# A change to a kernel

A Trainium2 kernel in Tile. Each change is traced through the code before it is run; then its result is given, and at the end why.

## The inputs

From the reference program:

~~~python
D_MODEL = 1024
BATCH = 1
SEQ = 512
DEPTH = 1
NORM_EPS = 1e-6
PLE_DIM = 256
RW_HEADS = 8
RW_HEAD_DIM = 64
RW_WIDTH = RW_HEADS * RW_HEAD_DIM
RW_DECAY_LORA = 64
RW_ICLR_LORA = 64
RW_GATE_LORA = 128
RW_GN_EPS = 64e-5
RW_COLS = 3 * RW_WIDTH + 2 * RW_DECAY_LORA + 2 * RW_ICLR_LORA + RW_GATE_LORA
MLA_HEADS = 8
MLA_NOPE_DIM = 64
MLA_ROPE_DIM = 32
MLA_V_DIM = 64
MLA_QK_DIM = MLA_NOPE_DIM + MLA_ROPE_DIM
MLA_Q_RANK = 256
MLA_KV_RANK = 128
MLA_COLS = MLA_Q_RANK + MLA_KV_RANK + MLA_ROPE_DIM
MLA_WIDTH = MLA_HEADS * MLA_V_DIM
ROPE_THETA = 10000.0
Q_BLOCK = 128
N_BRANCHES = 2
GATE_COLS = N_BRANCHES * D_MODEL
IN_COLS = RW_COLS + MLA_COLS + GATE_COLS
PEER_HEADS = 8
PEER_N_KEYS = 128
PEER_N_EXPERTS = PEER_N_KEYS * PEER_N_KEYS
PEER_TOPK = 16
PEER_QUERY_DIM = 256
PEER_HALF = PEER_QUERY_DIM // 2
TOKEN_BLOCK = 128
kernel_name = 'hybrid_rwkv7_mla_peer_block'
~~~

The reference program's inputs, by name, type and shape:

~~~text
x: float32 [1, 512, 1024]
p: float32 [1, 1, 512, 256]
positions: int32 [1, 512]
g_mix: float32 [1, 1024]
w_in: float32 [1, 1024, 4384]
rw_mu: float32 [1, 1920]
rw_w0: float32 [1, 2, 512]
rw_w2: float32 [1, 2, 64, 512]
rw_a0: float32 [1, 2, 512]
rw_a2: float32 [1, 2, 64, 512]
rw_g2: float32 [1, 128, 512]
rw_k_k: float32 [1, 512]
rw_k_a: float32 [1, 512]
rw_r_k: float32 [1, 512]
rw_gn_w: float32 [1, 512]
rw_gn_b: float32 [1, 512]
mla_g_qa: float32 [1, 256]
mla_w_qup: float32 [1, 256, 768]
mla_g_kva: float32 [1, 128]
mla_w_kvup: float32 [1, 128, 1024]
w_br_rwkv: float32 [1, 512, 1024]
w_br_mla: float32 [1, 512, 1024]
w_out: float32 [1, 1024, 1024]
g_ffn: float32 [1, 1024]
peer_w_q: float32 [1, 1024, 2048]
peer_sub_keys: float32 [1, 8, 2, 128, 128]
peer_u: float32 [1, 16384, 1024]
peer_v: float32 [1, 16384, 1024]
g_ple: float32 [1, 1024]
w_ple_gate: float32 [1, 1024, 1024]
w_ple_proj: float32 [1, 256, 1024]
g_final: float32 [1024]
~~~

## The kernel

This version passes the check below. Parts that the changes do not touch are left out, as marked.

~~~python
import contextlib
import itertools
import math
import numpy as np
import concourse.bass as bass
import concourse.tile as tile
from concourse import mybir
import concourse._compat as _compat
def _quiet(msg, *args, **kwargs):
    pass
_compat.warn_once_per_call_stack = _quiet
_compat.log.warn_once_per_call_stack = _quiet
F32 = mybir.dt.float32
F32R = mybir.dt.float32r
F16 = mybir.dt.float16
I32 = mybir.dt.int32
U32 = mybir.dt.uint32
AF = mybir.ActivationFunctionType
OP = mybir.AluOpType
AX = mybir.AxisListType
PSUM = bass.MemoryType.PSUM
DRAM = bass.MemoryType.DRAM
T, D = 512, 1024
NEXP = 16384
C0 = math.exp(-0.5)
_VEC = [("g_mix", 8), ("mu", 15), ("w0", 8), ("a0", 8), ("k_k", 4), ("k_a", 4), ("r_k", 4),
# ... lines 27 to 31 left out
NVEC = _o
def host_layout(x, p, positions, g_mix, w_in, rw_mu, rw_w0, rw_w2, rw_a0, rw_a2, rw_g2,
# ... lines 34 to 37 left out
    A = {}
# ... lines 39 to 48 left out
    vec = {"g_mix": cols(g_mix[0]), "mu": cols(rw_mu[0]), "w0": cols(rw_w0[0].reshape(-1)),
# ... lines 50 to 52 left out
           "inv": np.tile(inv, 8)[:, None]}
# ... lines 54 to 80 left out
def drive(main, fill, first=contextlib.nullcontext):
    while True:
        with first():
            need = next(main, None)
        if need is None:
            break
        while need > 0:
            got = next(fill, None)
            if got is None:
                break
            need -= got
def phase1(nc, tc, A, dbg):
    s = K()
    pool = tc.alloc_tile_pool
# ... lines 95 to 97 left out
    vec = const.tile([128, NVEC], F32, name="vec")
    nc.sync.dma_start(vec, A["vecs"])
    s.V = V = lambda n, i: vec[:, VOFF[n] + i:VOFF[n] + i + 1]
    def wload(src, pl=None, row=False):
        own = pl is s.E or pl is s.PL
        raw = (pl if own else s.W).tile([128, 8, 128], F32, name="wraw", bufs={s.E: RAWB, s.PL: 1}[pl] if own else 3)
        nc.sync.dma_start(raw, src)
        s.nw += 1
        pl = pl or (s.WX if s.WX and s.nw % 3 == 0 else s.W)
        hi = pl.tile([128, 8, 128], F32R, name="whi", **(dict(tag="row", bufs=ROWS) if row else {}))
        lo = pl.tile([128, 8, 128], F32R, name="wlo", **(dict(tag="row", bufs=ROWS) if row else {}))
        nc.scalar.activation(hi, raw, AF.Copy)
        nc.vector.tensor_sub(lo, raw, hi.bitcast(F32))
        return hi, lo
    s.wload = wload
    def mm3(out, hi, lo, xh, xl, ks):
        n = len(ks)
        for i, (kw, kx) in enumerate(ks):
            nc.tensor.matmul(out, hi[:, kw], xh[:, kx], start=(i == 0), stop=False)
            nc.tensor.matmul(out, hi[:, kw], xl[:, kx], start=False, stop=False)
            nc.tensor.matmul(out, lo[:, kw], xh[:, kx], start=False, stop=(i == n - 1))
    s.mm3 = mm3
    def split(hi, lo, src):
        nc.scalar.activation(hi, src, AF.Copy)
        nc.vector.tensor_sub(lo, src, hi.bitcast(F32))
    s.split = split
    ones = const.tile([128, 128], F32, name="ones")
    nc.vector.memset(ones, 1.0)
    it = const.tile([128, 128], I32, name="it")
    nc.gpsimd.iota(it, pattern=[[1, 128]], base=0, channel_multiplier=-1)
    itf = const.tile([128, 128], F32, name="itf")
    nc.vector.tensor_copy(itf, it)
    s.ident = ident = const.tile([128, 128], F32, name="ident")
    nc.vector.tensor_scalar(ident, itf, 0.0, None, op0=OP.is_equal)
    mask = const.tile([128, 2, 64], F32, name="mask")
# ... lines 133 to 136 left out
    head2 = const.tile([128, 2], F32, name="head2")
    same = const.tile([128, 128], F32, name="same")
# ... lines 139 to 144 left out
    same64 = const.tile([128, 128], F32, name="same64")
    nc.vector.tensor_scalar(same64, same, 1.0 / 64, None, op0=OP.mult)
    pp = pool(name="pp", bufs=2, space=PSUM)
    ppc = pool(name="ppc", bufs=3, space=PSUM, side="right")
    def mm_tile(shape=(128, 512), tag="mm"):
        return (ppc if tag in "cu" else pp).tile(list(shape), F32, name=tag, tag=tag, bufs=1 if tag == "u" else None)
    s.mm_tile = mm_tile
    def col_sums(ps, sq, ind, first, last):
        for tb in range(4):
            nc.tensor.matmul(ps[:, tb], sq[:, tb * 128:tb * 128 + 128], ind, start=first and tb == 0,
                             stop=last and tb == 3)
    def rsqrt(dst, src, scale, eps, pl, tag):
        sh = list(src.shape)
        m = pl.tile(sh, F32, name=tag + "m", tag=tag + "m", bufs=2)
        nc.vector.tensor_scalar(m, src, scale, eps, op0=OP.mult, op1=OP.add)
        (troot if tag in SQT else root)(dst, m, pl, tag)
    def root(dst, m, pl, tag):
        sh = list(m.shape)
        i = pl.tile(sh, I32, name=tag + "i", tag=tag + "i", bufs=2)
        t = pl.tile(sh, F32, name=tag + "t", tag=tag + "t", bufs=2)
        nc.vector.tensor_scalar(i, m.bitcast(I32), 1, None, op0=OP.logical_shift_right)
        nc.vector.tensor_scalar(dst.bitcast(I32), i, -1.0, float(0x5f375a00), op0=OP.mult, op1=OP.add)
        for _ in range(3):
            nc.vector.scalar_tensor_tensor(t, dst, -0.5, dst, op0=OP.mult, op1=OP.mult)
            nc.vector.tensor_mul(t, t, m)
            nc.vector.scalar_tensor_tensor(dst, t, 1.5, dst, op0=OP.add, op1=OP.mult)
    s.root = root
    def troot(dst, m, pl, tag):
        t = pl.tile(list(m.shape), F32, name=tag + "t", tag=tag + "t", bufs=2)
        nc.scalar.activation(dst, m, AF.Sqrt)
        nc.vector.reciprocal(dst, dst)
        nc.vector.scalar_tensor_tensor(t, dst, -0.5, dst, op0=OP.mult, op1=OP.mult)
        nc.vector.tensor_mul(t, t, m)
        nc.vector.scalar_tensor_tensor(dst, t, 1.5, dst, op0=OP.add, op1=OP.mult)
    s.rsqrt = rsqrt
    def spread(ps, r, k, pl=None, tag="spr"):
        if k > 1:
            w = pl.tile([128, 4, k, 128 // k], F32, name="spr", tag=tag)
            nc.vector.tensor_copy(w, r[:, :, :, None].to_broadcast([128, 4, k, 128 // k]))
        for tb in range(4):
            lhs = r[:, tb].to_broadcast([128, 128]) if k == 1 else w[:, tb].rearrange("p k c -> p (k c)")
            nc.tensor.matmul(ps[:, tb * 128:tb * 128 + 128], lhs, ident, start=True, stop=True)
    s.BIG = XN = pool(name="xn", bufs=1, side="right")
    xh = XN.tile([128, 8, T], F32R, name="xh")
    xl = XN.tile([128, 8, T], F32R, name="xl")
    def norm_sum(ps, x, c, pl):
        sq = pl.tile([128, T], F32, name="sq")
        nc.scalar.activation(sq, x, AF.Square)
        col_sums(ps, sq, ones[:, 0:1], c == 0, c == 7)
    def norm_split(ps, src, gname, h, l, pl, keep=None):
        r = pl.tile([128, 4, 1], F32, name="rs")
        rsqrt(r, ps, 1.0 / D, 1e-6, pl, "ns")
        pr = s.nm_tile() if keep else mm_tile()
        spread(pr, r, 1)
        for c in range(8):
            xn = pl.tile([128, T], F32, name="xnt")
            nc.vector.scalar_tensor_tensor(xn, src[:, c], V(gname, c), pr, op0=OP.mult, op1=OP.mult)
            split(h[:, c], l[:, c], xn)
            if keep:
                keep(c, xn)
    s.norm_split = norm_split
    X0 = pool(name="x0", bufs=2)
    xT = X0.tile([128, 8, T], F32, name="xT", bufs=1)
    for c in range(8):
        nc.sync.dma_start(xT[:, c], A["xT"][:, c])
    ps = mm_tile((128, 4, 1))
    for c in range(8):
# ... lines 212 to 214 left out
    def uchunk(oc, tag="mm"):
        hi, lo = wload(A["w_in"][oc])
        ps = mm_tile(tag=tag)
        mm3(ps, hi, lo, xh, xl, [(k, k) for k in range(8)])
        return ps
    UNS = 5200
    s.gdram = gdram = pool(name="gd", bufs=1, space=DRAM)
    gates_d = gdram.tile([16, 128, T], F32, name="gates_d")
    pk_d = gdram.tile([16, 128, 2048], F32, name="pk_d")
    v_d = gdram.tile([128, 8, 8, 64], F32, name="v_d")
    x_d = gdram.tile([128, 2, 32, 32], F32, name="x_d")
    xt_d = gdram.tile([128, 32, 32], F32, name="xt_d")
    MU = pool(name="mu", bufs=2)
    cqn = MU.tile([128, 3, T], F32, name="cqn", bufs=1)
    krs = MU.tile([64, T], F32, name="krs", bufs=1)
    R = pool(name="rw", bufs=1)
    WC = R.tile([128, 2, 4, 8], F32, name="wc")
    bonus = R.tile([128, 4, T], F32, name="bonus")
    lg = R.tile([128, T], F32, name="lg")
    U = R.tile([128, 2, 32, 32], F32, name="U", tag="Oa")
    RO = pool(name="ro", bufs=1)
    cosT = RO.tile([128, T], F32, name="cosT")
    sinT = RO.tile([128, T], F32, name="sinT")
    krt = RO.tile([128, T], F32, name="krt")
    def prep():
        P = pool(name="prep", bufs=2)
        lw = P.tile([128, T], F32, name="lw", bufs=1)
        la = P.tile([128, T], F32, name="la", bufs=1)
        omu = P.tile([128, 15], F32, name="omu", bufs=1)
        hmu = P.tile([128, 15], F32, name="hmu", bufs=1)
# ... lines 245 to 247 left out
        oka = P.tile([128, 4], F32, name="oka", bufs=1)
        nc.vector.tensor_scalar(oka, vec[:, VOFF["k_a"]:VOFF["k_a"] + 4], -1.0, 1.0, op0=OP.mult, op1=OP.add)
        w2 = P.tile([128, 512], F32, name="w2", bufs=1)
        nc.gpsimd.dma_start(w2, A["w2"])
        a2 = P.tile([128, 512], F32, name="a2", bufs=1)
        nc.gpsimd.dma_start(a2, A["a2"])
        upad = [P.tile([128, T + 2], F32, name=f"upad{i}", bufs=1) for i in range(2)]
        for u in upad:
# ... lines 256 to 258 left out
        def shifted(oc, dst):
            ps = uchunk(oc)
            u = upad[cnt[0] % 2]
            cnt[0] += 1
            nc.scalar.activation(u[:, 1:T + 1], ps, AF.Copy, scale=hmu[:, oc:oc + 1])
            t = P.tile([128, T], F32, name="sht")
            nc.vector.tensor_add(t, u[:, 0:T], u[:, 2:T + 2])
            nc.vector.scalar_tensor_tensor(dst, ps, omu[:, oc:oc + 1], t, op0=OP.mult, op1=OP.add)
        reset = P.tile([128, 8, 64], F32, name="reset", bufs=1)
# ... lines 268 to 271 left out
        B = {}
        def new(name, key, shape=(128, T), bufs=2):
            B[key] = P.tile(list(shape), F32, name=name, bufs=bufs)
            return B[key]
        def u_k(c):
            kS = new("kS", ("k", c))
            kk = new("kk", ("kk", c))
            shifted(4 + c, kS)
            nc.scalar.mul(kk, kS, V("k_k", c))
            sq = P.tile([128, T], F32, name="sht")
            nc.scalar.activation(sq, kk, AF.Square)
            B["sq", c] = sq
        def k_norm(c):
            kk = B["kk", c]
            ps = mm_tile((128, 4, 2), tag="c")
            col_sums(ps, B["sq", c], head2, True, True)
            n2 = P.tile([128, 4, 2], F32, name="n2")
            rn = P.tile([128, 4, 2], F32, name="rn")
            nc.vector.tensor_scalar(n2, ps, 1e-24, None, op0=OP.max)
            (troot if "kn" in SQT else root)(rn, n2, P, "kn")
            pr = mm_tile(tag="c")
            spread(pr, rn, 2, P)
            nc.vector.tensor_mul(kk, kk, pr)
        def u_r(c):
            shifted(c, new("rS", ("r", c)))
        def u_v(c):
            shifted(8 + c, new("vS", ("v", c)))
        def w_a(c, d):
# ... lines 300 to 302 left out
            sg = P.tile([128, T], F32, name="sg", bufs=1)
# ... lines 304 to 308 left out
            L = P.tile([128, T], F32, name="L", bufs=1)
            nc.vector.tensor_tensor_scan(L, reset.rearrange("p c t -> p (c t)"), sg, 0.0, op0=OP.mult, op1=OP.add)
            E = new("E", ("E", c, d), (128, 8, 65))
# ... lines 312 to 316 left out
        def abkr(c, d):
            bi, ki = (0, 1) if d == 0 else (1, 0)
            BK = new("bk", ("bk", c, d), (128, 8, 2, 64))
            AR = new("ar", ("ar", c, d), (128, 8, 2, 64))
# ... lines 321 to 323 left out
            nb = P.tile([128, T], F32, name="nb", bufs=1)
# ... lines 325 to 327 left out
            kd = P.tile([128, T], F32, name="kd", bufs=1)
            nc.vector.tensor_mul(kd, a, kS)
            nc.vector.tensor_mul(BK[:, :, ki], ch(rev(kd, d)), ch(Ei))
            if d == 0:
                nc.gpsimd.tensor_copy(bonus[:, c], kd)
            else:
                nc.vector.tensor_add(bonus[:, c], bonus[:, c], kd)
            for q in range(2):
                o = 1024 + (c * 2 + q) * 128
                nc.gpsimd.dma_start(pk_d[::2, d * 64:d * 64 + 64, o:o + 128].rearrange("k p t -> p k t"),
                                    AR[q * 64:q * 64 + 64].rearrange("p c a t -> p c (a t)"))
        def gram(c, d):
            AR = B["ar", c, d]
            BKf = B["bk", c, d].rearrange("p c a t -> p c (a t)")
            for half in range(2):
                gm = P.tile([128, 4, 2, 2, 64], F32, name="gm", bufs=3)
                for q in range(2):
# ... lines 345 to 350 left out
                    nc.vector.tensor_mul(gm[:, :, :, q], ps.rearrange("p i (a t) -> p i a t", a=2),
                                         mask[:, None].to_broadcast([128, 4, 2, 64]))
                o = (d * 4 + c) * 128
                nc.gpsimd.dma_start(pk_d[half * 8:half * 8 + 8, :, o:o + 128].rearrange("k s t -> s k t"),
                                    gm.rearrange("p c a q t -> p (c a) (q t)"))
            for q in range(2):
                for b in range(2):
                    r0, p0 = d * 64 + b * 32, d * 64 + (2 * c + q) * 8
                    o = (d * 4 + c) * 128 + q * 64 + b * 32
                    nc.sync.dma_start(U[p0:p0 + 8, b], pk_d[::2, r0:r0 + 32, o:o + 32])
            nc.vector.tensor_mul(BKf, BKf, WC[:, d, c, :, None].to_broadcast([128, 8, 128]))
        def bkt_(c, d):
            BKf = B["bk", c, d].rearrange("p c a t -> p c (a t)")
            bkt = P.tile([128, 8, 128], F32, name="bkt", bufs=1)
            for half in range(2):
                pt = mm_tile((128, 4, 128), tag="c")
                for i in range(4):
                    nc.tensor.transpose(pt[:, i], BKf[:, half * 4 + i], ident)
                nc.scalar.activation(bkt[:, half * 4:half * 4 + 4], pt, AF.Copy)
            o = 1024 + (d * 4 + c) * 128
            nc.gpsimd.dma_start(pk_d[1::2, :, o:o + 128].rearrange("k s t -> s k t"), bkt)
        def v_t(c):
            vS = B["v", c]
            vRS = P.tile([128, 8, 2, 64], F32, name="vRS", bufs=1)
            nc.vector.tensor_copy(vRS[:, :, 0], vS[:, ::-1].rearrange("p (c t) -> p c t", t=64))
            nc.gpsimd.tensor_copy(vRS[:, :, 1], vS.rearrange("p (c t) -> p c t", t=64))
            vtok = P.tile([128, 8, 128], F32, name="vtok", bufs=1)
            for half in range(2):
                pv = mm_tile((128, 4, 128), tag="c")
                for i in range(4):
                    cc = half * 4 + i
                    nc.tensor.transpose(pv[:, i], vRS[:, cc].rearrange("p a t -> p (a t)"), ident)
                nc.scalar.activation(vtok[:, half * 4:half * 4 + 4], pv, AF.Copy)
            nc.gpsimd.dma_start(v_d[:, :, 2 * c:2 * c + 2], vtok.rearrange("p c (h v) -> p c h v", h=2))
            t = P.tile([128, T], F32, name="sht")
            nc.vector.scalar_tensor_tensor(t, B["r", c], V("r_k", c), bonus[:, c], op0=OP.mult, op1=OP.mult)
# ... lines 387 to 420 left out
            bkt_(3, d)
        v_t(3)
        if dbg:
            nc.sync.dma_start(dbg["bonus"], bonus)
        P.release()
    def inverse():
        X = CH.tile([128, 2, 32, 32], F32, name="X", tag="pkQ")
        tmp = CH.tile([128, 2, 256], F32, name="xtmp", tag="sw", bufs=1)
        nc.vector.memset(X[:, 0], 0.0)
        nc.gpsimd.memset(X[:, 1], 0.0)
        nc.vector.memset(X.rearrange("p b r c -> p b (r c)")[:, :, ::33], 1.0)
        for k in range(31, 0, -1):
            w = 32 - k
            t = tmp[:, :, 0:k * w].rearrange("p b (r c) -> p b r c", r=k)
            nc.vector.tensor_mul(t, U[:, :, 0:k, k:k + 1].to_broadcast([128, 2, k, w]),
                                 X[:, :, k:k + 1, k:].to_broadcast([128, 2, k, w]))
            nc.vector.tensor_add(X[:, :, 0:k, k:], X[:, :, 0:k, k:], t)
        XTt = CH.tile([128, 32, 32], F32, name="XTt", tag="yv")
        nc.vector.tensor_copy(XTt, X[:, 0].rearrange("p r c -> p c r"))
        nc.gpsimd.dma_start(x_d, X)
        nc.gpsimd.dma_start(xt_d, XTt)
    def others():
        pss = None
        for i in range(3):
            ps = uchunk(15 + i, "s")
            nc.vector.tensor_copy(cqn[:, i], ps)
            yield UNS
        pss = mm_tile((128, 2, 4, 1), "c")
        for i in range(3):
            sq = MU.tile([128, T], F32, name="gt")
            nc.scalar.activation(sq, cqn[:, i], AF.Square, scale=1.0 / 16 if i < 2 else 1.0 / math.sqrt(128.0))
            col_sums(pss[:, i // 2], sq, ones[:, 0:1], i == 0, i == 2)
        rs = MU.tile([128, 2, 4, 1], F32, name="rs")
        rsqrt(rs, pss, 1.0, 1e-6, MU, "mr")
        ps = uchunk(18, "s")
        nc.scalar.activation(krs, ps[0:64], AF.Copy)
        yield UNS
        for j in range(2):
            pr = mm_tile(tag="s")
            spread(pr, rs[:, j], 1)
            for i in ((0, 1), (2,))[j]:
                nc.vector.scalar_tensor_tensor(cqn[:, i], cqn[:, i], V("g_qa", i) if i < 2 else V("g_kva", 0), pr,
                                               op0=OP.mult, op1=OP.mult)
        posi = MU.tile([128, T], I32, name="posi", tag="gt")
        nc.sync.dma_start(posi, A["pos"].to_broadcast([128, T]))
        ang = cosT
        nc.vector.tensor_copy(ang, posi)
        nc.vector.tensor_scalar(ang, ang, V("inv", 0), None, op0=OP.mult)
        nn = MU.tile([128, T], F32, name="nn", tag="gt")
        nc.vector.tensor_scalar(nn, ang, 1.0 / (2 * math.pi), 12582912.0, op0=OP.mult, op1=OP.add)
        nc.vector.tensor_scalar(nn, nn, -12582912.0, None, op0=OP.add)
        c1 = 6.28125
        c2 = float(np.float32(math.floor((2 * math.pi - c1) * 2 ** 22) / 2 ** 22))
        c3 = float(np.float32(2 * math.pi - c1 - c2))
        for cst in (c1, c2, c3):
            nc.vector.scalar_tensor_tensor(ang, nn, -cst, ang, op0=OP.mult, op1=OP.add)
        nc.vector.tensor_scalar(ang, ang, math.pi, -math.pi, op0=OP.min, op1=OP.max)
        nc.scalar.activation(sinT, ang, AF.Sin)
        nc.scalar.activation(nn, ang, AF.Abs)
        nc.vector.tensor_scalar(nn, nn, -1.0, math.pi / 2, op0=OP.mult, op1=OP.add)
        nc.scalar.activation(cosT, nn, AF.Sin)
        sgn = RO.tile([128, 1], F32, name="sgn")
        pid = RO.tile([128, 1], I32, name="pid")
        nc.gpsimd.iota(pid, pattern=[[0, 1]], base=0, channel_multiplier=1)
        nc.vector.tensor_scalar(pid, pid, 16, None, op0=OP.bitwise_and)
        nc.vector.tensor_copy(sgn, pid)
        nc.vector.tensor_scalar(sgn, sgn, 1.0 / 8, -1.0, op0=OP.mult, op1=OP.add)
        nc.vector.tensor_scalar(sinT, sinT, sgn, None, op0=OP.mult)
        kr2 = MU.tile([128, T], F32, name="kr2", tag="gt")
        nc.vector.tensor_mul(krt[64:96], krs[0:32], cosT[64:96])
        nc.vector.tensor_mul(kr2[64:96], krs[32:64], sinT[64:96])
        nc.vector.tensor_add(krt[64:96], krt[64:96], kr2[64:96])
    def gates(i0, i1):
        for i in range(i0, i1):
            ps = uchunk(19 + i, "u")
            gt = MU.tile([128, T], F32, name="gt")
            nc.scalar.activation(gt, ps, AF.Sigmoid)
            nc.sync.dma_start(gates_d[i], gt)
            yield UNS
    def gate(i, tag, n):
        hi, lo = wload(A["w_in"][19 + i])
        yield
        ps = mm_tile(tag=tag)
        for m in range(24):
            k, j = divmod(m, 3)
            nc.tensor.matmul(ps, (hi, hi, lo)[j][:, k], (xh, xl, xh)[j][:, k], start=(m == 0), stop=(m == 23))
            if m % n == n - 1 and m < 23:
                yield
        gt = MU.tile([128, T], F32, name="gt")
        nc.scalar.activation(gt, ps, AF.Sigmoid)
        nc.sync.dma_start(gates_d[i], gt)
    YM = pool(name="ym", bufs=1, side="right")
    ymla = YM.tile([128, 4, T], F32, name="ymla")
    oth = itertools.chain(others(), gates(0, NG))
    drive(prep(), oth)
    for _ in oth:
        pass
    CH = pool(name="ch", bufs=2)
    M = pool(name="mla", bufs=2, side="right")
    def chain():
        xtv = xt_d.rearrange("(d h c) r k -> d h c r k", d=2, h=8)
        xv = x_d.rearrange("(d h c) b r k -> d c b r h k", d=2, h=8)
        XS = [CH.tile([128, 8, 64], F32, name=f"Xs{i}", bufs=1) for i in range(2)]
        for x in XS:
            nc.gpsimd.memset(x, 0.0)
        S = CH.tile([128, 8, 64], F32, name="S")
        nc.vector.memset(S, 0.0)
        wc = CH.tile([128, 4, 2, 8], F32, name="wcd", bufs=1)
# ... lines 529 to 532 left out
        L = {}
        def load_p(cc):
            p = CH.tile([128, 2048], F32, name="pkP")
            nc.sync.dma_start(p, pk_d[2 * cc])
            L["ga", cc] = p[:, 0:1024].rearrange("p (d h t) -> p d h t", d=2, h=8)
            L["ar", cc] = p[:, 1024:2048].rearrange("p (h a t) -> p h a t", h=8, a=2)
        def load_q(cc):
            p = CH.tile([128, 2048], F32, name="pkQ")
            nc.sync.dma_start(p, pk_d[2 * cc + 1])
            L["gr", cc] = p[:, 0:1024].rearrange("p (d h t) -> p d h t", d=2, h=8)
            L["bk", cc] = p[:, 1024:2048].rearrange("p (d c t) -> p d c t", d=2, c=4)
        def load_v(cc):
            yv = L["yv", cc] = CH.tile([128, 2, 8, 64], F32, name="yv")
            nc.gpsimd.dma_start(yv[64:128, 0], v_d[64:128, cc])
            nc.gpsimd.dma_start(yv[0:64, 1], v_d[0:64, cc])
        def load_x(cc):
            Xt = L["xt", cc] = CH.tile([128, 8, 32], F32, name="Xt")
            for d in range(2):
                nc.gpsimd.dma_start(Xt[d * 64:d * 64 + 32], xtv[d, :, cc].rearrange("h r k -> r h k"))
                for b in range(2):
                    r0 = d * 64 + b * 32
                    nc.sync.dma_start(XS[cc % 2][r0:r0 + 32, :, b * 32:b * 32 + 32], xv[d, cc, b])
        def pre1(cc):
            ga, Xt, yv = L["ga", cc], L["xt", cc], L["yv", cc]
# ... lines 557 to 561 left out
            ax = L["ax", cc] = CH.tile([128, 8, 32], F32, name="ax")
# ... lines 563 to 568 left out
            zv = L["zv", cc] = CH.tile([128, 8, 64], F32, name="zv")
            nc.scalar.activation(zv, pzv, AF.Copy)
            return m
        def pre2(cc):
            ax = L["ax", cc]
            px = mm_tile((128, 8, 32), tag="c")
            Xs = XS[cc % 2]
            for h in range(8):
                for o in (0, 64):
                    m = nc.tensor.matmul(px[o:o + 32, h], ax[o + 32:o + 64, h], Xs[o + 32:o + 64, h, 32:64],
                                         start=True, stop=True)
            for o in (0, 64):
                nc.vector.tensor_copy(Xs[o:o + 32, :, 32:64], px[o:o + 32])
            return m
        gs = itertools.chain.from_iterable(gate(i, "u", NP) for i in range(16 - CG, 16))
        def piece(m, n=1):
            for _ in range(n):
                with tc.issue_after(m.ins):
                    next(gs, None)
# ... lines 588 to 597 left out
        for cc in range(8):
# ... lines 599 to 602 left out
            else:
# ... lines 604 to 607 left out
                z = CH.tile([128, 8, 64], F32, name="z")
# ... lines 609 to 620 left out
            nc.vector.tensor_copy(yv[0:64, 0], py[0:64])
            nc.scalar.activation(yv[64:128, 1], py[64:128], AF.Copy)
            if cc < 6:
                load_x(cc + 2)
            if cc < 7:
                sw = CH.tile([128, 8, 64], F32, name="sw", bufs=1)
                nc.vector.tensor_mul(sw, S, wc[:, :, cc:cc + 1].to_broadcast([128, 8, 64]))
                m = pre1(cc + 1)
            piece(m, PB_)
            yield YB
            if cc < 7:
# ... lines 632 to 637 left out
                Sn = CH.tile([128, 8, 64], F32, name="S")
                nc.vector.tensor_add(Sn, sw, pn)
            for h in range(8):
                for d in range(2):
                    o = d * 64
                    m = nc.tensor.matmul(po[o:o + 64, h], yv[:, d, h], g[:, d, h], start=(cc == 0 and h == 0), stop=(h == 7))
            for d in range(2):
                t0 = cc * 64 if d == 0 else (7 - cc) * 64
                for q in range(2):
                    o = Oa[q * 64:q * 64 + 64, :, t0:t0 + 64]
                    src = po[d * 64:d * 64 + 64, q::2, :] if d == 0 else po[d * 64:d * 64 + 64, q::2, ::-1]
                    if cc < 4:
                        nc.scalar.activation(o, src, AF.Copy)
                    else:
                        nc.vector.tensor_add(o, o, src)
            if cc < 7:
                m = pre2(cc + 1)
                S = Sn
# ... lines 656 to 660 left out
        for _ in gs:
            pass
        if dbg:
            nc.sync.dma_start(dbg["oa"], Oa)
        g2 = CH.tile([128, 512], F32, name="g2", tag="sw", bufs=1)
        nc.gpsimd.dma_start(g2, A["g2"])
        yield 2000
        for c in range(4):
# ... lines 669 to 671 left out
            sq = CH.tile([128, T], F32, name="gsq", tag="zv")
# ... lines 673 to 677 left out
            for c in (c - 1, c):
                ps = mm_tile((128, 4, 2), tag="c")
                col_sums(ps, L["sq", c], head2, True, True)
                rstd = CH.tile([128, 4, 2], F32, name="rstd")
                rsqrt(rstd, ps, 1.0 / 64, 64e-5, CH, "gn")
                L["r", c] = rstd
            yield 2500
            for c in (c - 1, c):
                pr = mm_tile(tag="c")
                spread(pr, L["r", c], 2, CH, "z")
                nc.vector.scalar_tensor_tensor(Oa[:, c], Oa[:, c], V("gn_w", c), pr, op0=OP.mult, op1=OP.mult)
                nc.vector.scalar_tensor_tensor(Oa[:, c], Oa[:, c], V("gn_b", c), bonus[:, c], op0=OP.add, op1=OP.add)
                pg = mm_tile(tag="c")
                nc.tensor.matmul(pg, g2[:, c * 128:c * 128 + 128], lg, start=True, stop=True)
                nc.vector.tensor_mul(Oa[:, c], Oa[:, c], pg)
        if dbg:
            nc.sync.dma_start(dbg["yrw"], Oa)
    def attn():
        wkv = M.tile([128, 2, 512], F32, name="wkv", bufs=1)
        nc.sync.dma_start(wkv, A["wkv"])
        vt = M.tile([128, 4, 512], F32, name="vt", bufs=1)
        for kb in range(4):
            ps = mm_tile(tag="mm")
            nc.tensor.matmul(ps, cqn[:, 2, kb * 128:kb * 128 + 128], wkv[:, 1], start=True, stop=True)
            nc.vector.tensor_copy(vt[:, kb], ps)
            yield 860
        YT = {}
        sc_ = 96.0 ** -0.5
        QK, EU = {}, {}
        def proj(h):
            wq = M.tile([128, 2, 128], F32, name="wq")
            nc.sync.dma_start(wq, A["wqup"][:, :, h * 128:h * 128 + 128])
            pq = mm_tile(tag="mm")
            for k in range(2):
                nc.tensor.matmul(pq, wq[:, k], cqn[:, k], start=(k == 0), stop=(k == 1))
            qh = M.tile([128, T], F32, name="qh")
            kh = M.tile([128, T], F32, name="kh")
            rt = M.tile([128, T], F32, name="rt", bufs=1)
            nc.scalar.activation(qh[0:64], pq[0:64], AF.Copy)
            nc.vector.tensor_mul(qh[64:96], pq[64:96], cosT[64:96])
            nc.vector.tensor_mul(rt[64:96], pq[96:128], sinT[96:128])
            nc.vector.tensor_add(qh[64:96], qh[64:96], rt[64:96])
            pk = mm_tile(tag="mm")
            nc.tensor.matmul(pk[0:64], wkv[:, 0, h * 64:h * 64 + 64], cqn[:, 2], start=True, stop=True)
            nc.scalar.activation(kh[0:64], pk[0:64], AF.Copy)
            nc.gpsimd.tensor_copy(kh[64:96], krt[64:96])
            QK[h] = qh, kh
        def score(n):
            h, qb = divmod(n, 4)
            qh, kh = QK[h]
            ps = mm_tile(tag="s")
            nc.tensor.matmul(ps, qh[0:96, qb * 128:qb * 128 + 128], kh[0:96], start=True, stop=True)
            mx = M.tile([128, 4], F32, name="mx", bufs=6)
            nc.vector.tensor_reduce(mx[:, 0:1], ps, axis=AX.X, op=OP.max)
            nc.vector.tensor_scalar(mx[:, 1:2], mx[:, 0:1], -sc_, None, op0=OP.mult)
            e = M.tile([128, T], F32, name="e", bufs=EB)
            nc.scalar.activation(e, ps, AF.Exp, scale=sc_, bias=mx[:, 1:2], accum_out=mx[:, 2:3])
            nc.vector.reciprocal(mx[:, 3:4], mx[:, 2:3])
            EU[n] = e, mx
        def trans(n):
            e, mx = EU[n]
            pt = mm_tile((128, 4, 128), tag="mm")
            for kb in range(4):
                nc.tensor.transpose(pt[:, kb], e[:, kb * 128:kb * 128 + 128], ident)
            eT = M.tile([128, 4, 128], F32, name="eT", bufs=EB)
            if n % 2:
                nc.scalar.activation(eT, pt, AF.Copy)
            else:
                nc.vector.tensor_copy(eT, pt)
            EU[n] = eT, mx
        def pv(n):
            h, qb = divmod(n, 4)
            eT, mx = EU[n]
            po = mm_tile((128, 64), tag="mm")
            for kb in range(4):
                nc.tensor.matmul(po, eT[:, kb], vt[:, kb, h * 64:h * 64 + 64], start=(kb == 0), stop=(kb == 3))
            if n % 8 == 0:
                YT[h // 2] = M.tile([128, 4, 128], F32, name="yt")
            nc.vector.tensor_scalar(YT[h // 2][:, qb, h % 2 * 64:h % 2 * 64 + 64], po, mx[:, 3:4], None, op0=OP.mult)
            if n % 8 == 7:
                c = h // 2
                pt = mm_tile((128, 4, 128), tag="mm")
                for qb in range(4):
                    nc.tensor.transpose(pt[:, qb], YT[c][:, qb], ident)
                nc.scalar.activation(ymla[:, c], pt.rearrange("p a b -> p (a b)"), AF.Copy)
        proj(0)
        yield 2600
        for n in range(36):
            if n < 32:
                if n % 4 == 1 and n < 28:
                    proj(n // 4 + 1)
# ... lines 769 to 772 left out
                trans(n - 2)
                yield 430
            if n >= 3 and n - 3 < 32:
                pv(n - 3)
                yield 430
        if dbg:
            nc.sync.dma_start(dbg["ymla"], ymla)
    inverse()
    Oa = R.tile([128, 4, T], F32, name="Oa")
    rest = itertools.chain(gates(NG, NG + CP), attn(), gates(NG + CP, 16 - CG))
    drive(chain(), rest, lambda: tc.high_priority(offset=HP) if HP else contextlib.nullcontext())
    for _ in rest:
        pass
    M.release()
    def wbr(b):
        for j in range(4):
            hi, lo = wload(A["w_br"][b * 4 + j])
            for o in range(2):
                oc = j * 2 + o
                ps = mm_tile(tag="mm")
                mm3(ps, hi, lo, yh, yl, [(o * 4 + k, k) for k in range(4)])
                gt = HM.tile([128, T], F32, name="gt")
                nc.gpsimd.dma_start(gt, gates_d[b * 8 + oc])
                yield oc, ps, gt
    HM = pool(name="hm", bufs=2, side="right")
    mp = HM.tile([128, 8, T], F32, name="mp", bufs=1)
    yh = HM.tile([128, 4, T], F32R, name="yh", bufs=1)
    yl = HM.tile([128, 4, T], F32R, name="yl", bufs=1)
    for i in range(4):
        split(yh[:, i], yl[:, i], ymla[:, i])
    for oc, ps, gt in wbr(1):
        nc.vector.tensor_mul(mp[:, oc], gt, ps)
    CH.release()
    RO.release()
    ppc.release()
    s.x1T = x1T = s.BIG.tile([128, 8, T], F32, name="x1T", tag="xl")
    nc.sync.dma_start(x1T, A["xT"])
    s.PL = PL = pool(name="ple", bufs=2)
    H = pool(name="mrg", bufs=2)
    yh = H.tile([128, 4, T], F32R, name="yh", bufs=1)
    yl = H.tile([128, 4, T], F32R, name="yl", bufs=1)
    for i in range(4):
        split(yh[:, i], yl[:, i], Oa[:, i])
    mh = s.BIG.tile([128, 8, T], F32R, name="mh", tag="xh")
    ml = H.tile([128, 8, T], F32R, name="ml", bufs=1)
    for oc, ps, gt in wbr(0):
        if oc == 0:
            praw = PL.tile([128, 8, 128], F32, name="wraw", bufs=1)
            nc.sync.dma_start(praw, A["pT"].rearrange("p a (b t) -> p (a b) t", t=128))
            plh = PL.tile([128, 8, 128], F32R, name="ph", bufs=1)
            pll = PL.tile([128, 8, 128], F32R, name="pl", bufs=1)
            split(plh, pll, praw)
            pw = [wload(A["w_pp"][k].rearrange("p (k c) -> p k c", k=8), PL) for k in range(2)]
        nc.vector.tensor_mul(gt, gt, ps)
        nc.vector.tensor_add(gt, gt, mp[:, oc])
        split(mh[:, oc], ml[:, oc], gt)
    s.nsum = mm_tile((128, 4, 1), "s")
    for oc in range(8):
# ... lines 831 to 836 left out
    HM.release()
    YM.release()
    s.pp_d = gdram.tile([4, 128, D], F32, name="pp_d")
    flat = lambda x: x.rearrange("p k c -> p (k c)")
    for tb in range(4):
        for half in range(2):
# ... lines 843 to 849 left out
            st = PL.tile([128, T], F32, name="pst")
            nc.scalar.activation(st, ps, AF.Copy)
            nc.gpsimd.dma_start(s.pp_d[tb, :, hs], st)
    s.left = [PL, R, MU]
    if dbg:
        nc.sync.dma_start(dbg["x1T"], x1T)
    s.pp = pp
    s.hh = s.BIG.tile([128, 8, T], F32R, name="hh", tag="xh")
    return s
CG = 8
CP = 0
NP = 6
PA_ = 1
PB_ = 1
PC_ = 1
HP = 0
YA = 800
YB = 800
YC = 800
NG = 8
EB = 2
NEG = -3.0e38
GS = 32768.0
SQT = ('kn',)
NDT = 384
CW, CN = 48, 70
RAWB = 3
PF = 3
ROWS = 3
G0 = 40
LEAD = 5
NA = 4
NS = 84
def phase2(nc, tc, s, A, out, dbg):
    pool = tc.alloc_tile_pool
    V, ident, split = s.V, s.ident, s.split
    BF = mybir.dt.bfloat16
    C2 = pool(name="c2", bufs=1, side="right")
    x1_d = s.gdram.tile([4, 128, D], F32, name="x1_d")
    h2t = C2.tile([128, D], F32, name="h2t")
    gate3 = C2.tile([128, 128], F32, name="gate3")
    e3 = C2.tile([128, 128], I32, name="e3")
    acc = C2.tile([128, D], F32, name="acc")
    pre = C2.tile([128, 128], F32, name="pre")
    def gather(table, hk):
        r = C2.tile([128, D], F32, name="row", bufs=ROWS)
        nc.gpsimd.indirect_dma_start(out=r, out_offset=None, in_=table,
                                     in_offset=bass.IndirectOffsetOnAxis(ap=e3[:, hk:hk + 1], axis=0))
        return r
# ... lines 899 to 912 left out
    HN = pool(name="hn", bufs=1, side="right")
    hh = s.hh
    hl = HN.tile([128, 8, T], F32R, name="hl")
    PA = pool(name="pa", bufs=2, space=PSUM, side="right")
    PB = {"q": pool(name="pq", bufs=2, space=PSUM, side="right")}
    def pb(shape, tag):
        return PB[tag].tile(list(shape), F32, name=tag, tag=tag)
    s.nm_tile = lambda: PA.tile([128, 512], F32, name="pa")
    N2 = pool(name="n2", bufs=2)
    def keep(c, xn):
        if c % 4 == 0:
            s.pk = s.nm_tile()
        nc.tensor.transpose(s.pk[:, c % 4 * 128:c % 4 * 128 + 128], xn[:, 384:512], ident)
        if c % 4 == 3:
            nc.scalar.activation(h2t[:, (c - 3) * 128:(c + 1) * 128], s.pk, AF.Copy)
    s.norm_split(s.nsum, s.x1T, "g_ffn", hh, hl, N2, keep)
    for x in [N2] + s.left:
# ... lines 930 to 933 left out
    GA = pool(name="ga", bufs=NA)
    RT = pool(name="rt", bufs=2)
    sv = RT.tile([128, 4, 16, 16], F32, name="sv", bufs=1)
    si = RT.tile([128, 4, 16, 16], U32, name="si", bufs=1)
    pT = [RT.tile([128, NDT], F16, name=f"pT{i}", bufs=1) for i in range(4)]
    io8 = RT.tile([128, 128, 8], F16, name="io8", bufs=1)
    nc.gpsimd.iota(io8, pattern=[[1, 128], [0, 8]], base=0, channel_multiplier=0, allow_small_or_imprecise_dtypes=True)
    io16 = RT.tile([128, 16, 16, 8], BF, name="io16", bufs=1)
    nc.gpsimd.iota(io16, pattern=[[1, 16], [0, 128]], base=0, channel_multiplier=0, allow_small_or_imprecise_dtypes=True)
    cands = [RT.tile([128, 8, CN], F32, name=f"cand{i}", bufs=1) for i in range(2)]
    for x in cands:
        nc.gpsimd.memset(x, NEG)
    def acts():
        for i in range(128):
            hi, lo = s.wload(A["uT"][i])
            pa = PA.tile([128, NDT], F32, name="pa")
# ... lines 950 to 954 left out
            ga = GA.tile([128, 12, 32], F32, name="gs", bufs=2) if spill else GA.tile([128, 12, 32], F32, name="ga")
            nc.scalar.activation(ga.rearrange("p b t -> p (b t)"), pa, AF.Gelu)
            if spill:
                nc.sync.dma_start(ga_d[i - NA], ga)
            GAT.append(ga)
            yield 3910
    GAT = []
    act = acts()
    s.gd = s.gdram.tile([12, 128, 128, 32], F32, name="gd")
    ga_d = s.gdram.tile([NS, 128, 12, 32], F32, name="ga_d")
    def routing():
        RW = pool(name="rw", bufs=2)
        sk = RW.tile([128, 16, 128], F32, name="sk", bufs=1)
        nc.sync.dma_start(sk, A["skT"])
        q_ = {}
        def scores(hc):
# ... lines 971 to 974 left out
            sc = RW.tile([128, 4, 128], F32, name="sc")
            nc.scalar.activation(sc, pq, AF.Copy)
            for tb in range(4):
                v, ix, x = sv[:, tb, hc], si[:, tb, hc], sc[:, tb]
# ... lines 979 to 983 left out
        for hc in range(16):
# ... lines 985 to 987 left out
            qT = RW.tile([128, T], F32, name="qT")
            nc.scalar.activation(qT, ps, AF.Copy)
            q_[hc] = qT
            if hc:
                scores(hc - 1)
            if 5 <= hc < 13:
                tb, half = divmod(hc - 5, 2)
                pt = pb((128, 512), "g")
                for i in range(4):
                    nc.tensor.transpose(pt[:, i * 128:i * 128 + 128], s.x1T[:, half * 4 + i, tb * 128:tb * 128 + 128], ident)
                xt = RW.tile([128, 512], F32, name="x1t")
                nc.scalar.activation(xt, pt, AF.Copy)
                nc.gpsimd.dma_start(x1_d[tb, :, half * 512:half * 512 + 512], xt)
        yield 1500
        scores(15)
        RW.release()
        OH = pool(name="oh", bufs=2)
        def pick(tb):
            vv = sv[:, tb].rearrange("p (h c) k -> p h c k", c=2)
            cand = cands[tb % 2]
            for a, o, n in ((0, 0, 16), (1, 16, 8), (2, 24, 5), (3, 32, 4), (4, 40, 3)):
                nc.vector.tensor_add(cand[:, :, o:o + n], vv[:, :, 0, a:a + 1].to_broadcast([128, 8, n]), vv[:, :, 1, 0:n])
            pair = cand[:, :, CW:CN].rearrange("p h (a b) -> p h a b", b=2)
            nc.vector.tensor_add(pair[:, :, 0:3], vv[:, :, 0, 5:8, None].to_broadcast([128, 8, 3, 2]),
                                 vv[:, :, 1, None, 0:2].to_broadcast([128, 8, 3, 2]))
            nc.vector.tensor_add(pair[:, :, 3:11, 0], vv[:, :, 0, 8:16], vv[:, :, 1, 0:1].to_broadcast([128, 8, 8]))
            top = OH.tile([128, 8, 16], F32, name="top")
            pos = OH.tile([128, 8, 16], U32, name="pos")
# ... lines 1016 to 1022 left out
            ab = OH.tile([128, 2, 16, 8], BF, name="ab")
            t = OH.tile([128, 4, 128], F32, name="abt", bufs=1)
            u = OH.tile([128, 2, 2, 128], F32, name="abu", bufs=1)
            ti = OH.tile([128, 3, 128], U32, name="abi", bufs=1)
# ... lines 1027 to 1038 left out
            nc.vector.tensor_sub(u[:, 1], u[:, 1], u[:, 0])
            nc.vector.tensor_mul(u[:, 1], u[:, 1], t[:, 3:4].to_broadcast([128, 2, 128]))
            hk = lambda x: x.rearrange("p (h k) -> p k h", h=8)
            for c in range(2):
                nc.vector.tensor_add(ab[:, c], hk(u[:, 0, c]), hk(u[:, 1, c]))
            ij = OH.tile([128, 2, 16, 8], F32, name="ij")
            for c in range(2):
                lst = OH.tile([128, 16, 8], BF, name="lst")
                nc.vector.tensor_copy(lst, si[:, tb].rearrange("p (h c) k -> p c k h", c=2)[:, c])
                oh = OH.tile([128, 16, 16, 8], BF, name="ohr", bufs=1)
                nc.vector.tensor_tensor(oh, ab[:, c:c + 1].to_broadcast([128, 16, 16, 8]), io16, op=OP.is_equal)
                nc.vector.tensor_mul(oh, oh, lst[:, :, None, :].to_broadcast([128, 16, 16, 8]))
                for n in (8, 4, 2):
                    nc.vector.tensor_add(oh[:, 0:n], oh[:, 0:n], oh[:, n:2 * n])
                nc.vector.tensor_add(ij[:, c], oh[:, 0], oh[:, 1])
            ge = OH.tile([128, 8, 16], F32, name="ge")
            zs = OH.tile([128, 8], F32, name="zs")
            nc.vector.tensor_sub(ge, top, top[:, :, 0:1].to_broadcast([128, 8, 16]))
            nc.scalar.activation(ge, ge, AF.Exp)
            nc.vector.tensor_reduce(zs, ge, axis=AX.X, op=OP.add)
            nc.vector.reciprocal(zs, zs)
            gt = (gate3 if tb == 3 else OH.tile([128, 128], F32, name="gtk")).rearrange("p (k h) -> p k h", h=8)
            nc.vector.tensor_mul(gt, ge.rearrange("p h k -> p k h"), zs[:, None, :].to_broadcast([128, 16, 8]))
            f = lambda x: x.rearrange("p k h -> p (k h)")
            return f(ij[:, 0]), f(ij[:, 1]), f(gt)
        def group(b):
            st = OH.tile([128, 128, 32], F32, name="st")
            for t8 in range(4):
                t0 = b * 32 + t8 * 8
                sh = [128, 128, 8]
                oj, oi, oh, ol = (OH.tile(sh, F16, name=n) for n in ("oj", "oi", "ohi", "olo"))
                of = lambda x: x[:, None, t0:t0 + 8].to_broadcast(sh)
                nc.vector.tensor_tensor(oj, io8, of(pT[1]), op=OP.is_equal)
                nc.vector.tensor_tensor(oi, io8, of(pT[0]), op=OP.is_equal)
                nc.vector.tensor_mul(oh, oi, of(pT[2]))
                nc.vector.tensor_mul(ol, oi, of(pT[3]))
                for h in range(2):
# ... lines 1076 to 1080 left out
                    nc.scalar.activation(st[:, :, t8 * 8 + h * 4:t8 * 8 + h * 4 + 4], pg.rearrange("p t i -> p i t"),
                                         AF.Copy, scale=1.0 / GS)
                yield 700
            nc.gpsimd.dma_start(s.gd[b], st)
        ei, ej, _ = pick(3)
        nc.vector.scalar_tensor_tensor(e3, ei, 128.0, ej, op0=OP.mult, op1=OP.add)
        for tb in range(3):
            tt = pick(tb)
            yield 16000 if tb == 0 else 4000
            pt = pb((128, 3, 128), "g")
            for i in range(3):
                nc.tensor.transpose(pt[:, i], tt[i], ident)
            tk = slice(tb * 128, tb * 128 + 128)
            for i in range(3):
                nc.scalar.activation(pT[i][:, tk], pt[:, i], AF.Copy, scale=GS if i == 2 else 1.0)
            nc.vector.scalar_tensor_tensor(pT[3][:, tk], pt[:, 2], GS, pT[2][:, tk], op0=OP.mult, op1=OP.subtract)
            for b in range(tb * 4, tb * 4 + 4):
                yield from group(b)
        if dbg:
            nc.sync.dma_start(dbg["e3"], e3)
            nc.sync.dma_start(dbg["gate3"], gate3)
        OH.release()
    def limited():
        for x in act:
            yield x
            if len(GAT) >= NA + NS:
                return
    lim = limited()
    drive(routing(), lim)
    for _ in lim:
        pass
    RT.release()
    PB["g"].release()
    PB["q"].release()
    PO = pool(name="po", bufs=1, space=PSUM)
    x1t = s.x1T.rearrange("p c t -> p (c t)").rearrange("p (b d) -> p b d", b=4)
    nc.sync.dma_start(x1t, x1_d.rearrange("b p d -> p b d"))
    po = [PO.tile([128, 2, 512], F32, name=f"po{i}") for i in range(3)]
    s.E = E = pool(name="ex", bufs=2)
    flat = lambda x: x.rearrange("p k c -> p (k c)")
    tr = lambda: PA.tile([128, 512], F32, name="pa")
    def ple_in(tb, xh, xl):
        x2 = x1t[:, tb]
        ss = F3.tile([128, 1], F32, name="ss")
        r = F3.tile([128, 1], F32, name="r")
        nc.scalar.activation(sq, x2, AF.Square, accum_out=ss)
        s.rsqrt(r, ss, 1.0 / D, 1e-6, F3, "fa")
        xg = F3.tile([128, D], F32, name="xg")
        nc.vector.scalar_tensor_tensor(xg, x2, r, gp, op0=OP.mult, op1=OP.mult)
        for half in range(2):
            pt = tr()
            for i in range(4):
                k = half * 4 + i
                nc.tensor.transpose(pt[:, i * 128:i * 128 + 128], xg[:, k * 128:k * 128 + 128], ident)
            ks = slice(half * 4, half * 4 + 4)
            split(xh[:, ks], xl[:, ks], pt.rearrange("p (k t) -> p k t", k=4))
    def ple_mm(xs, z, pe):
        for half in range(2):
# ... lines 1139 to 1149 left out
    def ple_out(tb, half, z, st):
        if half == 0:
            st["p"] = F3.tile([128, D], F32, name="ppt")
            nc.gpsimd.dma_start(st["p"], s.pp_d[tb])
            st["ss"] = F3.tile([128, 2], F32, name="fs", bufs=4)
        hs = slice(half * 512, half * 512 + 512)
        x3, ss = x1t[:, tb, hs], st["ss"]
        sg = F3.tile([128, 512], F32, name="sg")
# ... lines 1158 to 1161 left out
        m, r = (F3.tile([128, 1], F32, name="f" + n, bufs=6) for n in "mr")
# ... lines 1163 to 1168 left out
        for h in range(2):
            hs = slice(h * 512, h * 512 + 512)
            nc.vector.scalar_tensor_tensor(x1t[:, tb, hs], x1t[:, tb, hs], r, gf[:, hs], op0=OP.mult, op1=OP.mult)
            (nc.gpsimd, nc.sync)[h].dma_start(out[0, tb * 128:tb * 128 + 128, hs], x1t[:, tb, hs])
    def ple(tbs, xs, z):
        sts = [{} for _ in tbs]
        for n, (half, zt) in enumerate(ple_mm(xs, z, 3 not in tbs)):
            if n % 4 == 3:
                for tb, zj, st in zip(tbs, zt, sts):
                    ple_out(tb, half, zj, st)
            yield 0
    NL, LT = 116, 4
# ... lines 1181 to 1189 left out
    def load(n):
        if n >= 128:
            return
        i = order[n]
        if i % 4 == 0:
            g4 = G4[i // 4] = E.tile([128, 12, 4, 32], F32, name="g4", bufs=3)
            nc.sync.dma_start(g4.rearrange("p b i t -> p b (i t)"),
                              s.gd[:, :, i:i + 4].rearrange("b j i t -> j b (i t)"))
        if NA <= i < NA + NS:
            GAT[i] = E.tile([128, 12, 32], F32, name="gl", bufs=PF + 1)
            nc.sync.dma_start(GAT[i], ga_d[i - NA])
    for n in range(PF):
        load(n)
    for n, i in enumerate(order):
        if n == NL:
# ... lines 1205 to 1208 left out
            gp = F3.tile([128, D], F32, name="gp", bufs=1)
            nc.sync.dma_start(gp, A["g_ple"].to_broadcast([128, D]))
            gf = F3.tile([128, D], F32, name="gf", bufs=1)
            nc.sync.dma_start(gf, A["g_fin"].to_broadcast([128, D]))
            sq = C2.tile([128, D], F32, name="sq", tag="row", bufs=ROWS)
            XG = s.BIG.tile([128, 4, 8, 128], F32R, name="xg4", tag="xh")
            XF = F3.tile([128, 2, 8, 128], F32R, name="xg2", bufs=1)
# ... lines 1216 to 1228 left out
        wh = E.tile([128, NDT], F32R, name="wh", bufs=LT)
        wl = E.tile([128, NDT], F32R, name="wl", bufs=LT)
# ... lines 1231 to 1260 left out
        for _ in ple(tbs, [xs[tb] for tb in tbs], lambda j, h: po[tbs[j]][:, h]):
# ... lines 1262 to 1273 left out
def kernel(**inputs):
# ... lines 1275 to 1278 left out
    A = {n: nc.dram_tensor("in_" + n, a.shape, mybir.dt.from_np(a.dtype), kind="ExternalInput").ap()
         for n, a in arrays.items()}
    out = nc.dram_tensor("out_0", (1, T, D), F32, kind="ExternalOutput").ap()
# ... lines 1282 to 1287 left out
~~~

## The check

Each version is built for the chip and then run in the instruction-level simulator with its race detector on. The run must end, and the outputs must be finite and agree with the reference within bounds. A version can fail by a data race, a semaphore race, a deadlock, NaN or inf, wrong values, a read of memory that it has not written, or a refusal by the build. The simulator fills memory that was never written with NaN and refuses most reads of bytes that still belong to an earlier tile. Tile gives a tile its slot at its first write; tiles of one tag take their slots in the order in which the code first writes them, while other ready work may be reordered; a deadlock over slots is found when the kernel is built.

## Change 1, to the kernel above

~~~diff
--- before.py
+++ after.py
@@ -424,21 +424,25 @@
             nc.sync.dma_start(dbg["bonus"], bonus)
         P.release()
     def inverse():
-        X = CH.tile([128, 2, 32, 32], F32, name="X", tag="pkQ")
-        tmp = CH.tile([128, 2, 256], F32, name="xtmp", tag="sw", bufs=1)
-        nc.vector.memset(X[:, 0], 0.0)
-        nc.gpsimd.memset(X[:, 1], 0.0)
-        nc.vector.memset(X.rearrange("p b r c -> p b (r c)")[:, :, ::33], 1.0)
+        X = [YM.tile([128, 32, 32], F32, name=f"X{b}", tag=f"ym{b}") for b in range(2)]
+        tmp = MU.tile([128, 2, 256], F32, name="xtmp", tag="gt")
+        for b in range(2):
+            (nc.vector, nc.gpsimd)[b].memset(X[b], 0.0)
+        for b in range(2):
+            nc.vector.memset(X[b].rearrange("p r c -> p (r c)")[:, ::33], 1.0)
         for k in range(31, 0, -1):
             w = 32 - k
-            t = tmp[:, :, 0:k * w].rearrange("p b (r c) -> p b r c", r=k)
-            nc.vector.tensor_mul(t, U[:, :, 0:k, k:k + 1].to_broadcast([128, 2, k, w]),
-                                 X[:, :, k:k + 1, k:].to_broadcast([128, 2, k, w]))
-            nc.vector.tensor_add(X[:, :, 0:k, k:], X[:, :, 0:k, k:], t)
+            t = [tmp[:, b, 0:k * w].rearrange("p (r c) -> p r c", r=k) for b in range(2)]
+            for b in range(2):
+                nc.vector.tensor_mul(t[b], U[:, b, 0:k, k:k + 1].to_broadcast([128, k, w]),
+                                     X[b][:, k:k + 1, k:].to_broadcast([128, k, w]))
+            for b in range(2):
+                nc.vector.tensor_add(X[b][:, 0:k, k:], X[b][:, 0:k, k:], t[b])
         XTt = CH.tile([128, 32, 32], F32, name="XTt", tag="yv")
-        nc.vector.tensor_copy(XTt, X[:, 0].rearrange("p r c -> p c r"))
-        nc.gpsimd.dma_start(x_d, X)
-        nc.gpsimd.dma_start(xt_d, XTt)
+        nc.vector.tensor_copy(XTt, X[0].rearrange("p r c -> p c r"))
+        for b in range(2):
+            nc.sync.dma_start(x_d[:, b], X[b])
+        nc.sync.dma_start(xt_d, XTt)
     def others():
         pss = None
         for i in range(3):
@@ -510,7 +514,6 @@
         nc.scalar.activation(gt, ps, AF.Sigmoid)
         nc.sync.dma_start(gates_d[i], gt)
     YM = pool(name="ym", bufs=1, side="right")
-    ymla = YM.tile([128, 4, T], F32, name="ymla")
     oth = itertools.chain(others(), gates(0, NG))
     drive(prep(), oth)
     for _ in oth:
@@ -692,6 +695,7 @@
                 nc.vector.tensor_mul(Oa[:, c], Oa[:, c], pg)
         if dbg:
             nc.sync.dma_start(dbg["yrw"], Oa)
+    ymla = []
     def attn():
         wkv = M.tile([128, 2, 512], F32, name="wkv", bufs=1)
         nc.sync.dma_start(wkv, A["wkv"])
@@ -701,6 +705,8 @@
             nc.tensor.matmul(ps, cqn[:, 2, kb * 128:kb * 128 + 128], wkv[:, 1], start=True, stop=True)
             nc.vector.tensor_copy(vt[:, kb], ps)
             yield 860
+        ym = [YM.tile([128, 2, T], F32, name=f"ym{b}", tag=f"ym{b}") for b in range(2)]
+        ymla.extend(ym[c // 2][:, c % 2] for c in range(4))
         YT = {}
         sc_ = 96.0 ** -0.5
         QK, EU = {}, {}
@@ -759,7 +765,7 @@
                 pt = mm_tile((128, 4, 128), tag="mm")
                 for qb in range(4):
                     nc.tensor.transpose(pt[:, qb], YT[c][:, qb], ident)
-                nc.scalar.activation(ymla[:, c], pt.rearrange("p a b -> p (a b)"), AF.Copy)
+                nc.scalar.activation(ymla[c], pt.rearrange("p a b -> p (a b)"), AF.Copy)
         proj(0)
         yield 2600
         for n in range(36):
@@ -776,10 +782,13 @@
                 pv(n - 3)
                 yield 430
         if dbg:
-            nc.sync.dma_start(dbg["ymla"], ymla)
+            for c in range(4):
+                nc.sync.dma_start(dbg["ymla"][:, c], ymla[c])
     inverse()
     Oa = R.tile([128, 4, T], F32, name="Oa")
-    rest = itertools.chain(gates(NG, NG + CP), attn(), gates(NG + CP, 16 - CG))
+    for _ in gates(NG, NG + CP):
+        pass
+    rest = itertools.chain(attn(), gates(NG + CP, 16 - CG))
     drive(chain(), rest, lambda: tc.high_priority(offset=HP) if HP else contextlib.nullcontext())
     for _ in rest:
         pass
@@ -799,7 +808,7 @@
     yh = HM.tile([128, 4, T], F32R, name="yh", bufs=1)
     yl = HM.tile([128, 4, T], F32R, name="yl", bufs=1)
     for i in range(4):
-        split(yh[:, i], yl[:, i], ymla[:, i])
+        split(yh[:, i], yl[:, i], ymla[i])
     for oc, ps, gt in wbr(1):
         nc.vector.tensor_mul(mp[:, oc], gt, ps)
     CH.release()
@@ -856,17 +865,17 @@
     s.pp = pp
     s.hh = s.BIG.tile([128, 8, T], F32R, name="hh", tag="xh")
     return s
-CG = 8
-CP = 0
+CG = 4
+CP = 8
 NP = 6
 PA_ = 1
 PB_ = 1
 PC_ = 1
-HP = 0
+HP = 1500
 YA = 800
 YB = 800
 YC = 800
-NG = 8
+NG = 4
 EB = 2
 NEG = -3.0e38
 GS = 32768.0
~~~

### Trace

1. The diff, in order.
 - `inverse()`: X becomes two tiles `[128, 32, 32]` in YM, tags `ym0`/`ym1`. `tmp` moves from CH tag `sw` to MU tag `gt`. The memsets, products and sums run per b. The stores of `x_d` and `xt_d` go to `nc.sync`.
 - The eager `ymla` tile in YM goes. A list `ymla` is filled in `attn()` from two `[128, 2, T]` tiles, tags `ym0`/`ym1`.
 - The transposed output, the debug store and the later split index that list.
 - `gates(NG, NG + CP)` runs to its end before `rest` is built.
 - Constants: CG 8→4, CP 0→8, HP 0→1500, NG 8→4.

2. Gate coverage. The prep fill takes `gates(0, NG)` = 0..3, and the loop over `oth` drains it. The new loop takes `gates(4, 12)` = 4..11. `gates(NG + CP, 16 - CG)` = `gates(12, 12)` is empty. `gs` takes `range(16 - CG, 16)` = 12..15. Each of the 16 rows of `gates_d` is written once, before `wbr` reads `gates_d[b * 8 + oc]`. `for _ in gs: pass` finishes any piece left over, and `next(gs, None)` tolerates an early end.

3. Sizes. X[b] is 32*32*4 = 4096 bytes per partition, and ym[b] is 2*512*4 = 4096. YM holds 4096 + 4096 = 8192, as the old `ymla` did with 4*512*4. `tmp` is 2*256*4 = 2048, the same as `gt` with 512*4. In CH, `pkQ` stays at 8192 from `load_q` and `sw` at 2048 from the chain. No tag grows.

4. Can YM take tiles after M has been allocated above it on the right? X is made in `inverse()`, called after `M = pool(...)`. The kernel already adds tags to an open pool under others: `sgn` and `pid` enter RO inside `others()` while `prep` is open, and C2 gets `row` after HN and later right-side pools. A late tag is therefore sized with its pool.

5. The recurrence by hand.
 - First trip, k=31, w=1: `t[b]` is `tmp[:, b, 0:31]` as [31, 1]. U[:, b, 0:31, 31:32] is [128,31,1]. X[b][:, 31:32, 31:] is [128,1,1], broadcast to [128,31,1]. The sum goes to X[b][:, 0:31, 31:], shape [31,1].
 - Middle, k=16, w=16: 256 elements, exactly one half of `tmp`. U gives [128,16,1], X gives [128,1,16], both broadcast to [128,16,16].
 - Last, k=1, w=31: `tmp[:, b, 0:31]` as [1,31]. X[b][:, 0:1, 1:] is [1,31].
 The b=0 and b=1 halves of `tmp` do not overlap, and neither b reads the other's X, so splitting the loops keeps the values. Unwritten bytes of `tmp` are never read.

6. Initial contents. X[0] is cleared on Vector, X[1] on GpSimd. The Vector memset then sets `[:, ::33]` of 1024 elements: 0, 33, ..., 1023, which is 32 diagonal elements. X[1]'s diagonal write follows another engine's write to the same tile, an overlapping write that Tile tracks by tile history. All of X is written before k=31 reads it.

7. Vector reads what Vector wrote just before: `t[b]` goes from the mul to the add, X from the add to the next mul. The Trainium skill warns that the pipeline drain alone does not make such a same-engine read safe. These are ordinary tile accesses outside any `tile_critical`, so the read-after-write edges and waits come from Tile. The two-input operands all start at partition 0, so no quadrant mismatch arises.

8. Stores. `x_d[:, b]` is [128,32,32], matching X[b]. Both b are written, so `xv[d, cc, b]` finds both halves. `load_x` reads `x_d` on sync and `xt_d` on gpsimd. Could a sync read overtake the sync store? The skill says that two DMAs through one queue are not ordered in completion, so queue order is no answer. The DRAM objects are tiles of `gdram`, so each read carries a dependency on its store, and the wait is on that store's completion. The gpsimd read of `xt_d` likewise crosses queues by a wait.

9. Reuse of `ym0`. ym[0] is first written in `pv(7)`, c=0, by ScalarE. X[0]'s last readers are the DMA to `x_d[:, 0]` and the copy to XTt. For `ym1`, first written at n=23 (h=5, c=2), the reader is the DMA to `x_d[:, 1]`. All of these are earlier in code and need nothing from attention, so the slot frees. Does any X access fall after the ym write in code? None: the chain reads `x_d`, not X.

10. Names and coverage of `ymla`. It is bound before `attn` runs. `extend` fills four entries after the `vt` loop, before `proj(0)`. c = h//2 takes 0,1,2,3 at n=7,15,23,31, and `pv(n - 3)` reaches 31 at n=34. All of `ymla[0..3]`, each [128, 512], are written before `split(..., ymla[i])`, since `rest` is drained first. `YM.release()` stays after that.

11. The `gt` tag, two buffers. `tmp` follows `kr2` and the gt tiles of gates 0..3, all finished earlier in code. Gates 4..11 come next, each with one gt ended by its own store. `tmp` is fully used before gate 4's gt. No cycle.

12. Could HP=1500 let chain work take slots that earlier work needs? First writes within a tag keep code order. A cycle would need some tile whose slot is held by one with accesses later in code. Chain gates use `u` (one bank), W tags and `gt`. Gates 4..11 complete before the chain in code, and the rest generator uses `mm` and `s` in PSUM, with no `wload`. One chain gate is open at a time: the bank's evacuation precedes the next gate's first matmul. The edges of `tc.issue_after(m.ins)` point to an earlier `m`, so they go backwards only. Priority reorders ready work and removes no dependency.

13. U and Oa share tag `Oa`. `inverse()` reads U down to k=1. Oa's first write in the chain comes later in code and waits for U's release, whatever the priority. `CH.tile` XTt keeps tag `yv` at 4096 bytes, the size of yv, and its only later reader is the `xt_d` store, with no dependence on the chain.

14. Parts of `chain`, `pre1`, `gram`, `attn` and `prep` are left out; the verdict does not rest on them.

15. Weighing: no fault found. The riskiest new access is the ScalarE write of `ymla[0]` over X[0]'s bytes while a sync DMA may be reading them. It is closed by the shared `tag=f"ym{b}"` with one buffer, which makes the write wait for the release of X. The remaining doubt is the scheduler under priority 1500. The forecast is a pass.

Verdict before the run: it passes the check (chance of passing: 85 in 100).

### Result

The version passed the check.

## Why change 1 passed

A near version deadlocked:

~~~text
DeadlockException: Deadlock detected!
Tile x1T_4903 (needed by I-4904, InstDMACopy from kernel.py::809) is waiting for a slot of tag 'xl' of pool 'xn' (bufs=1); all of that tag's slots are held by xl_96.
Tile u_2249 (needed by I-2250, InstMatmult from kernel.py::116) is waiting for a slot of tag 'u' (without tag= or offset=, a tile's tag is its name) of pool 'ppc' (bufs=1); all of that tag's slots are held by u_2236.
Tile whi_2426 (needed by I-2428, InstActivation from kernel.py::109) is waiting for a slot of tag 'whi' (without tag= or offset=, a tile's tag is its name) of pool 'w' (bufs=2); all of that tag's slots are held by whi_2245, whi_2348.
[cut]
~~~

From that version to this one (the hunks that bear on the fault; 6 others are left out):

~~~diff
--- before.py
+++ after.py
@@ -777,8 +783,11 @@
                 yield 430
         if dbg:
-            nc.sync.dma_start(dbg["ymla"], ymla)
+            for c in range(4):
+                nc.sync.dma_start(dbg["ymla"][:, c], ymla[c])
     inverse()
     Oa = R.tile([128, 4, T], F32, name="Oa")
-    rest = itertools.chain(gates(NG, NG + CP), attn(), gates(NG + CP, 16 - CG))
+    for _ in gates(NG, NG + CP):
+        pass
+    rest = itertools.chain(attn(), gates(NG + CP, 16 - CG))
     drive(chain(), rest, lambda: tc.high_priority(offset=HP) if HP else contextlib.nullcontext())
     for _ in rest:
@@ -857,15 +866,15 @@
     s.hh = s.BIG.tile([128, 8, T], F32R, name="hh", tag="xh")
     return s
-CG = 6
-CP = 10
+CG = 4
+CP = 8
 NP = 6
 PA_ = 1
 PB_ = 1
 PC_ = 1
-HP = 0
+HP = 1500
 YA = 800
 YB = 800
 YC = 800
-NG = 0
+NG = 4
 EB = 2
 NEG = -3.0e38
~~~

The weak place is PSUM tag `u`, which has one slot (`bufs=1 if tag == "u"`). A chain `gate(...)` keeps its `u` tile open across yields: 24 matmuls in pieces of `NP` = 6. Any whole gate traced by `drive` in between asks for that slot.

In the near version, `rest` began with `gates(NG, NG + CP)` = `gates(0, 10)` beside chain gates 10 to 15. The message has `u_2249`, needed by an `InstMatmult` at `kernel.py::116` (by line count the first matmul of `mm3`, so a `gates` tile), waiting on `u_2236`. Only 12 ids lie between the two tiles, too few for 24 matmuls, so `u_2236` was an unfinished chain gate. Its later pieces also carry `tc.issue_after(m.ins)` edges. `whi_2426` then waits on both `w` slots, one of them `whi_2245`, likely loaded for `u_2249`. The lines shown do not name the edge that closes the cycle; `xl`, held by operand `xl_96`, is likely a consequence.

Here `for _ in gates(NG, NG + CP): pass` traces gates 4 to 11 before `chain()` starts, and `gates(12, 12)` is empty, so no foreign `u` tile falls inside an open gate. The starting kernel was protected by `CP = 0` with `NG = 8`, `CG = 8`: both ranges in `rest` were empty. The rule comes from the code and the stated slot order.

The trace in hindsight. The forecast was right. Step 12 decided it: gates 4 to 11 end before the chain in code, the remaining fill has no `wload`, and one chain gate is open at a time. Step 2 supplies the ranges, 0..3, 4..11, 12..15, which recount correctly. 

Step 15 ranked the reuse of X's bytes by `ymla[0]` as riskiest; the near version's run shows that the `u` slot was the more fragile place. Step 4 inferred from other pools that a late tag is accepted, and step 12's claim about `attn` tags rests partly on left-out lines. The pass settles the first for the build, along with the doubt about priority 1500; on the second it shows only that no slot cycle arose. Timing on the chip is not run.

To carry over. When work with a single-slot tag is moved into a generator interleaved with another that holds a tile of that tag across yields, list the first writes in traced order and check that no foreign tile of the tag falls before the open tile's last access. Evaluate every range built from the changed constants.
